# A change to a kernel

A Trainium2 kernel in raw Bass. Each change is traced through the code before it is run; then its result is given, and at the end why.

## The inputs

From the reference program:

~~~python
D_MODEL = 1024
BATCH = 1
SEQ = 256
DEPTH = 2
GRID_W = 64
CTX_LEN = 256
N_MIXERS = 3
MIX_CONV = 0
MIX_ATTN = 1
MIX_MLSTM = 2
NORM_EPS = 1e-6
FFN_HIDDEN = 2816
CONV_WIDTH = 3
ATTN_HEAD_DIM = 128
ATTN_Q_HEADS = D_MODEL // ATTN_HEAD_DIM
ATTN_KV_HEADS = 2
ATTN_GROUP = ATTN_Q_HEADS // ATTN_KV_HEADS
ATTN_Q_DIM = ATTN_Q_HEADS * ATTN_HEAD_DIM
ATTN_KV_DIM = ATTN_KV_HEADS * ATTN_HEAD_DIM
ATTN_QKV_DIM = ATTN_Q_DIM + 2 * ATTN_KV_DIM
Q_BLOCK = 128
ROPE_THETA = 10000.0
MLSTM_HEADS = 4
MLSTM_DV = D_MODEL // MLSTM_HEADS
MLSTM_DK = MLSTM_DV // 2
MLSTM_CHUNK = 64
MLSTM_KD = MLSTM_HEADS * MLSTM_DK
MLSTM_N_GATES = 4 * MLSTM_HEADS
MLSTM_KVG_DIM = MLSTM_KD + D_MODEL + MLSTM_N_GATES
MLSTM_IN_DIM = MLSTM_KVG_DIM + MLSTM_KD + D_MODEL
N_MEM = 256
D_MIX = D_MODEL
SB_HEADS = 8
SB_HEAD_DIM = (D_MIX // 2) // SB_HEADS
SB_WIDTH = SB_HEADS * SB_HEAD_DIM
SB_BLOCK = 128
RET_HEADS = 4
RET_HEAD_DIM = (D_MIX // 2) // RET_HEADS
RET_WIDTH = RET_HEADS * RET_HEAD_DIM
def setup_inputs(seed=0):
    out = dict(first_inputs(seed))
    for name, value in second_inputs(seed + 1).items():
        if name != "x":
            out[name + "_2"] = value
    return out
def setup_inputs(seed=0):
    import zlib
    import numpy as np
    out = dict(_drawn_inputs(seed))
    spreads = {}
    factors = {'attn_q_g': 6.551,
     'attn_k_g': 6.704,
     'mix_norm_2': 3.548,
     'sb_norm_2': 4.801,
     'ret_norm_2': 5.603,
     'xa_norm_2': 8.0,
     'mem_norm_2': 7.642,
     'peer_norm_2': 8.139,
     'final_norm_2': 32.161}
    for name, (base, spread) in spreads.items():
        noise = np.random.default_rng([zlib.crc32(name.encode()), seed]).standard_normal(out[name].shape)
        drawn = base * np.exp(spread * noise) if base else spread * noise
        out[name] = jnp.asarray(drawn.astype(out[name].dtype))
    for name, factor in factors.items():
        out[name] = (out[name] * factor).astype(out[name].dtype)
    return out
~~~

## The kernel

This version passes the check below. Parts that the changes do not touch are left out, as marked.

~~~python
from contextlib import ExitStack, contextmanager
import numpy as np
P = 128
D = 1024
KD = D // P
TOK = 256
F = 2816
KF = F // P
SLOTS = 4
MOD_UNITS = 144
MOD_TILE = [3, 0, 4, 5, 1, 6, 2, 7]
MOD_BY_PE, MOD_BY_DVE = (1, 4, 6), (0, 2, 3, 5, 7)
EARLY = 2 * KD
LATE_PAIRS = (MOD_UNITS - EARLY) // 2
# ... lines 15 to 22 left out
HD = 128
QH, KVH = 8, 2
SBH, SBD = 8, 64
RH = 4
XH = 4
PH, PK, NK = 8, 16, 128
SPAN = 384
CTX, LAT = slice(0, TOK), slice(TOK, 2 * TOK)
# ... lines 31 to 46 left out
LAYER_VECS = 40
# ... lines 48 to 64 left out
    def next(self, k=1):
        self.n += k
        return self.at(self.n)
# ... lines 68 to 84 left out
def two_blocks(nc, io):
# ... lines 86 to 90 left out
    with ctx:
        def sb(name, cols, dt=f32):
# ... lines 93 to 105 left out
        layer_vecs = sb("layer_vecs", LAYER_VECS)
# ... lines 107 to 119 left out
            def take(self, name, cols, dt=f32, **dims):
                start, self.at = self.at, self.at + cols
                assert self.at <= self.end, (name, self.at - self.end)
                tile = nc.alloc_sbuf_tensor_at(name, [P, cols], dt, offset=region + 4 * start)[:, :]
                if dims:
                    (k, n), = dims.items()
                    tile = tile.rearrange(f"p ({k} t) -> p {k} t", **{k: n})
                return tile
# ... lines 128 to 134 left out
        def arena(first=0):
            return Area(arena_at + first, arena_cols - first)
# ... lines 137 to 141 left out
        x1 = area.take("x1", KD * 512, k=KD)
        h1 = area.take("h1", KD * 512, k=KD)
        squares1 = h1
# ... lines 145 to 169 left out
        av = area.take("av", 4 * 256, c=4)
        area.at += AHEAD
        ao_hi = area.take("ao_hi", QH * TOK, f32r, k=QH)
        ao_lo = area.take("ao_lo", QH * TOK, f32r, k=QH)
        area = arena()
        x2 = area.take("x2", KD * TOK, k=KD)
        h2 = area.take("h2", KD * TOK, k=KD)
        squares2 = h2
        squares0 = arena(KD * TOK * 3).take("squares0", KD * TOK, k=KD)
        area.at += AHEAD
        mixed_hi = area.take("mixed_hi", KD * TOK, f32r, k=KD)
        mixed_lo = area.take("mixed_lo", KD * TOK, f32r, k=KD)
# ... lines 182 to 192 left out
        stick = area.take("stick", SBH * SPAN)
        decayed = area.take("decayed", RH * SPAN)
        heads_o = area.take("heads_o", 4 * TOK, c=4)
# ... lines 196 to 202 stand in the diff
        x_k = arena(base).take("x_k", KD * TOK, k=KD)
        x_v = arena(z_at).take("x_v", 2 * D, s=2)
        area = arena(z_at + SBH * SPAN)
        x_q = area.take("x_q", KD * TOK, k=KD)
        area.at += AHEAD
        x_o_hi = area.take("x_o_hi", KD * TOK, f32r, k=KD)
        x_o_lo = area.take("x_o_lo", KD * TOK, f32r, k=KD)
        area = arena(base)
# ... lines 211 to 230 left out
        h2_hi = h2_area.take("h2_hi", KD * TOK, f32r, k=KD)
        h2_lo = h2_area.take("h2_lo", KD * TOK, f32r, k=KD)
# ... lines 233 to 260 left out
        after = P * len(MIX_CONSTS)
# ... lines 262 to 266 left out
        ps = [ps_pairs[n // 2][:, n % 2 * 512:(n % 2 + 1) * 512] for n in range(8)]
# ... lines 268 to 272 left out
        def by_halves(tile):
            return tile.rearrange("p (a t) -> p a t", a=2)
        def unpaired(bank):
# ... lines 276 to 283 stand in the diff
        def gain_col(layer, sub, tile, stream):
            c = ((layer * 3 + sub) * KD + tile) * 2 + stream
            return gain[:, c:c + 1]
# ... lines 287 to 291 left out
        unit_used = sem("unit_used")
        for name in [
# ... lines 294 to 299 left out
            "split",
# ... lines 301 to 326 left out
        S = sems
# ... lines 328 to 331 left out
        def _(sp):
# ... lines 333 to 364 left out
            sp.dma_start(x1[:, :, CTX], io["ctx"]).then_inc(x_loaded, 16)
            sp.dma_start(x1[:, :, LAT], io["x"]).then_inc(x_loaded, 16)
# ... lines 367 to 378 left out
            for n in range(4):
# ... lines 380 to 385 left out
                for half in range(2):
                    begun = SLOTS if n == half == 0 else 0
# ... lines 388 to 390 left out
            for layer in range(LAYERS):
# ... lines 392 to 401 left out
                def acts_load(pair, slot, stored=1):
                    if stored:
                        sp.wait_ge(S[f"spilled{slot}"], spilled[slot].next(16 * stored))
                    sp.dma_start(acts_in[:, 2 * slot:2 * slot + 2, :], acts_dram[pair]).then_inc(S[f"acts_back{slot}"], 16)
# ... lines 406 to 423 left out
            for half, ready in enumerate(("left_ready", "right_ready")):
                sp.wait_ge(S[ready], 2)
# ... lines 426 to 454 left out
        def _(pe):
# ... lines 456 to 458 left out
            def take():
                slot = unit.n % SLOTS
                pe.wait_ge(S["low_ready"], unit.next())
                return [part[:, slot * UNIT:(slot + 1) * UNIT] for part in (high, low)]
# ... lines 463 to 466 left out
            def paired3(out, a, b, start, stop, **more):
                return product3(pairs_of(out), a, [in_pairs(part) for part in b], start, stop, **more)
# ... lines 469 to 488 left out
            def pair(hi, lo):
                return lambda k: (hi[:, k, :], lo[:, k, :])
            def pair_rows(hi, lo):
                return lambda k, s: (hi[:, k, s * P:(s + 1) * P], lo[:, k, s * P:(s + 1) * P])
            def wait(name, k=1):
                pe.wait_ge(S[name], T[name].next(k))
# ... lines 495 to 526 left out
            def project_first(outs, rhs, per_tile=1):
                w = [take() for _ in outs]
                def parts(n, k):
                    return [part[:, k * P:(k + 1) * P] for part in w[n]], [in_pairs(part) for part in rhs[n](k)]
                banks = [pairs_of(out) for out in outs]
                for k in range(KD // 2):
                    wait("normed", per_tile)
# ... lines 534 to 537 left out
                    wait("split")
# ... lines 539 to 541 left out
                T["normed"].next(per_tile * (KD - KD // 2))
                for n in range(len(outs)):
                    for k in range(KD // 2, KD):
                        if n == 0:
                            wait("split")
# ... lines 547 to 566 left out
            def down_tiles(cols):
# ... lines 568 to 571 left out
                rhs = pair(up_hi, up_lo) if t == 512 else pair(up3_hi, up3_lo)
                def tile(o, ready=None):
                    wait("residual_added")
                    for k0, nk in DOWN:
                        project(ps[4 + o % 2][:, 0:t], rhs, nk, k0, HALF, ready)
                for o in range(4):
                    tile(o, None if o else hidden_tile)
# ... lines 579 to 587 stand in the diff
            def project_couple(outs, rhs, ready):
                w = [take() for _ in outs]
                def tiles(n, ks):
                    for k in ks:
                        if n == 0:
                            ready(k)
                        mm = paired3(outs[n], [part[:, k * P:(k + 1) * P] for part in w[n]], rhs(k), k == 0, k == KD - 1)
                    return mm
                for n in range(len(outs)):
                    tiles(n, range(KD - 1))
                for n in range(len(outs)):
                    tiles(n, (KD - 1,)).then_inc(unit_used, 1)
            def to_sbuf(n, rhs, t, fresh=False, rows=0, between=None, ready=None):
# ... lines 601 to 607 left out
                for u in range(4 * fresh, n):
                    if u >= 4:
                        pe.wait_ge(S["evacuated"], T["evacuated"].at(first + u - 3))
                    if not ready or u >= 2:
# ... lines 612 to 620 left out
            def scores(items, q, k, nk, keys):
                def score(n):
                    h, qt = items[n]
                    for j in range(nk):
# ... lines 625 to 631 stand in the diff
                    for kt in range(key_tiles):
                        mm = pe.transpose(ps[2 + n % 2][:, kt * P:(kt + 1) * P], probs[:, n % 2, kt * P:(kt + 1) * P], ident)
                    mm.then_inc(S["flipped"], 1)
                def weigh_values(n):
                    h = items[n][0]
                    wait("flip_copied")
                    if n >= 2:
                        wait("split")
                    for o in range(n_out):
                        for kt in range(key_tiles):
                            mm = pe.matmul(ps[4 + n % 2][:, o * P:(o + 1) * P], v(h, o, kt),
                                           probs_t[:, n % 2, kt * P:(kt + 1) * P], start=(kt == 0),
                                           stop=(kt == key_tiles - 1))
                    mm.then_inc(S["pv_ready"], 1)
                count = len(items)
                for n in range(count + 3):
                    if scored <= n < count:
# ... lines 649 to 654 stand in the diff
            wait("ones_ready")
            pe.wait_ge(cond_loaded, 32)
            for s in range(2):
                for half in range(2):
                    col = s * D + half * 512
                    mm = pe.matmul(ps[2 + 2 * s + half][:, :], ones_row, cond_row[:, col:col + 512], start=True, stop=True)
# ... lines 661 to 758 left out
            project_rows([ps[2 + s][:, 0:KVH * HD] for s in range(4)], pair_rows(h1_hi, h1_lo), KVH * HD, between=last_queries)
            T["evacuated"].next(4)
            wait("head_ready", 2)
            items = [(h, qt) for h in range(QH) for qt in range(2)]
            score = scores(items, lambda h, j, qt: q_heads[:, h, qt * P:(qt + 1) * P], lambda h, j: qk[:, 4 + h // 4, :], 1, 512)
# ... lines 764 to 772 stand in the diff
            def layer_sums():
                wait("gathered")
                pe.wait_ge(S["squared"], T["squared"].value())
# ... lines 776 to 780 left out
            for layer in range(LAYERS):
                def tile_scaled(k):
                    wait("normed")
                    wait("split")
                def between_first(u, first):
                    if u == 1:
                        layer_sums()
                    if u == 2:
                        norm_scale(whole, alone=False)
# ... lines 790 to 799 left out
                def memory_keys(c, bank):
                    project(ps[bank][:, 0:TOK], pair(mem_hi, mem_lo))
# ... lines 802 to 805 left out
                def memory_values(half, banks):
                    project_rows([ps[n][:, :] for n in banks], pair_rows(mem_hi, mem_lo), 512)
                    T["evacuated"].next(2)
                wait("mix_loaded", 16)
                for hd in range(SBH):
                    if hd >= 4:
                        wait("z_copied")
                    part = slice(hd % 2 * SBD, (hd % 2 + 1) * SBD)
                    q, k = sb_q[part, hd // 2, :], sb_k[part, hd // 2, :]
# ... lines 815 to 821 stand in the diff
                wait("z_copied", 4)
                for hd in range(SBH):
                    wait("stick_in")
# ... lines 825 to 895 left out
                out_tiles(pair(mixed_hi, mixed_lo), TOK, gained=True)
                items = [(hd, qt) for hd in range(XH) for qt in range(2)]
                score = scores(items, lambda hd, j, qt: x_q[:, 2 * hd + j, qt * P:(qt + 1) * P],
                               lambda hd, j: x_k[:, 2 * hd + j, :], 2, TOK)
                def between_queries(u, first):
                    if u == 4:
                        norm_sums(squares2, whole, alone=False)
                    if u >= 5:
                        pe.wait_ge(S["evacuated"], T["evacuated"].at(first + u))
# ... lines 905 to 913 stand in the diff
                for u in range(4):
                    for c in query_tiles(u):
                        if c == 15:
                            wait("tile_low", KD)
                        if c >= 4:
                            pe.wait_ge(S["split"], T["split"].at(split + c - 3))
# ... lines 920 to 923 left out
                    if u == 0:
                        norm_sums(squares2, whole, alone=False)
                    pe.wait_ge(S["split"], T["split"].at(split + 4 * u + 4))
# ... lines 927 to 1008 left out
        def _(act):
            T = tallies()
            all_t = list(T.values())
            def wait(name, k=1):
                act.wait_ge(S[name], T[name].next(k))
# ... lines 1014 to 1034 left out
            def residual_squares(x, sq, cols, units, table=True, gained=None):
                if table:
                    act.preload_act_table_set("sqrt_and_others")
                for o in range(KD):
                    first = x is x1 and o == KD - 1
                    used(units - first)
                    T["residual_added"].next()
                    act.wait_ge(S["residual_added"], T["residual_added"].value(2))
                    if gained:
                        hi, gain_at = gained
                        act.activation(hi[:, o, :], x[:, o, :], ACT.Copy, scale=gain_at(o))                            .then_inc(S["normed"], 1)
                    square(x, sq, o, cols, ps[7][:, TOK:2 * TOK] if sq is squares2 else None)
# ... lines 1047 to 1051 left out
            def shift(layer, sub, streams):
                wait("vectors_ready")
                for k in range(KD):
                    for cols, stream in streams:
                        wait("scaled")
# ... lines 1057 to 1066 stand in the diff
            def late_load(slot, pair):
                act.wait_ge(S["late_used"], T["late_used"].value(1))
                act.dma_start(late_raw[:, slot * 2 * UNIT:(slot + 1) * 2 * UNIT], io["mod_late"][pair])\
                    .then_inc(S[f"late_full{slot}"], 16)
            def activate_tiles(n, func, t, late=None, last=False):
                def tile(f, pair):
                    wait("unit_used")
                    wait("product_ready")
                    act.activation(by_halves(act_out[:, f % 2, 0:t]), unpaired(ps[f % 2][:, 0:t]), func).then_inc(S["activated"], 1)
                    if pair is not None:
                        late_load((late + f + 1) % 2, pair + 1)
# ... lines 1078 to 1086 left out
            def to_sbuf(outs, func=ACT.Copy, first=0):
                for u, out in enumerate(outs, first):
                    wait("unit_used")
                    act.activation(by_halves(out), unpaired(ps[u % 4][:, 0:out.shape[-1]]), func).then_inc(S["evacuated"], 1)
                    refill()
            def rows_to_sbuf(outs, units, bank=0):
                used(units)
                for s, out in enumerate(outs):
                    act.activation(out, ps[bank + s][:, 0:out.shape[-1]], ACT.Copy).then_inc(S["evacuated"], 1)
            def softmax_heads(items, scale, keys, out, n_out, ahead=None):
                def flip(n):
                    wait("flipped")
                    act.activation(probs_t[:, n % 2, 0:keys], ps[2 + n % 2][:, 0:keys], ACT.Copy)\
                        .then_inc(S["flip_copied"], 1)
                def result(n):
                    wait("pv_ready")
                    act.activation(out(*items[n]), ps[4 + n % 2][:, 0:n_out * P].rearrange("p (o t) -> p o t", o=n_out),
                                   ACT.Copy).then_inc(S["o_copied"], 1)
                def exponentials(n):
                    wait("max_ready")
                    act.activation(probs[:, n % 2, 0:keys], score_bank(n)[:, 0:keys], ACT.Exp,
                                   bias=stats[:, 2 + n % 2:3 + n % 2], scale=scale(n),
                                   accum_out=stats[:, 4 + n % 2:5 + n % 2]).then_inc(S["exp_ready"], 1)
                count = len(items)
                if ahead:
                    exponentials(0)
                    ahead()
                for n in range(count + 3):
                    if n >= 3:
                        result(n - 3)
                    if 2 <= n < count + 2:
                        flip(n - 2)
                    if n < count and not (ahead and n == 0):
                        exponentials(n)
# ... lines 1121 to 1130 left out
            act.activation(sum_row, ps[7][0:1, :], ACT.Copy).then_inc(S["row_kept"], 1)
# ... lines 1132 to 1137 left out
            two, one = [(CTX, 1), (LAT, 0)], [(LAT, 0)]
# ... lines 1139 to 1161 left out
            def heads_to_sbuf(parts, first):
                for u, (out, squared) in enumerate(parts):
# ... lines 1164 to 1166 left out
                    act.activation(by_halves(squared), bank, ACT.Square).then_inc(S["evacuated"], 1)
# ... lines 1168 to 1180 left out
            for s in range(4):
                act.activation(av[:, s, :], ps[2 + s][:, 0:KVH * HD], ACT.Copy).then_inc(S["evacuated"], 1)
            T["evacuated"].next(14)
            softmax_heads([(h, qt) for h in range(QH) for qt in range(2)], lambda n: head_inverse[:, 8 + n:9 + n], 512,
                          lambda h, qt: ao_hi[:, h:h + 1, qt * P:(qt + 1) * P], 1)
            residual_squares(x1, squares1, LAT, 1)
            act.wait_ge(loaded, 32)
            ffn(1, 2, LAT, one, (None, None), x2, squares0, (h2_hi, lambda k: vecs2[:, k:k + 1]))
            whole = slice(0, TOK)
            for layer in range(LAYERS):
                used(2)
                roots(whole)
                act.dma_start(mem_raw, io["mem"]).then_inc(S["mem_loaded"], 16)
                act.dma_start(tables_m, io["tables_m"]).then_inc(S["mix_loaded"], 16)
                used(6)
                wait("mem_loaded", 16)
                squares(mem_raw, mem_squares, whole, ps[7][:, TOK:2 * TOK])
# ... lines 1198 to 1204 stand in the diff
                    used(1)
                    wait("evacuated")
                    act.activation(r_g[:, c, :], r_g[:, c, :], ACT.Silu).then_inc(S["gate_ready"], 1)
                act.preload_act_table_set("natural_log_exp_and_others")
                for hd in range(SBH):
                    wait("z_ready")
                    act.activation(z[:, hd * SPAN:(hd + 1) * SPAN], ps[hd % 4][:, 0:SPAN], ACT.Copy, scale=SBD ** -0.5)\
                        .then_inc(S["z_copied"], 1)
                for half in range(2):
                    wait("z_copied", 4)
                    part = slice(half * 4 * SPAN, (half + 1) * 4 * SPAN)
                    act.activation(soft[:, part], z[:, part], ACT.Abs).then_inc(S["act_step"], 1)
                    wait("act_step")
                    act.activation(soft[:, part], soft[:, part], ACT.Exp, scale=-1.0).then_inc(S["act_step"], 1)
                    wait("act_step")
                    act.activation(soft[:, part], soft[:, part], ACT.Ln, bias=1.0).then_inc(S["soft_ready"], 1)
                def memory_keys(c, bank):
                    wait("unit_used")
                    act.activation(by_halves(x_k[:, c, :]), unpaired(ps[bank][:, 0:TOK]), ACT.Copy).then_inc(S["evacuated"], 1)
# ... lines 1224 to 1231 left out
                for hd in range(SBH):
                    wait("stick_arg")
                    part = stick[:, hd * SPAN:(hd + 1) * SPAN]
                    act.activation(part, part, ACT.Relu, scale=-1.0).then_inc(S["act_step"], 1)
                    wait("act_step")
                    act.activation(part, part, ACT.Exp, scale=-1.0).then_inc(S["stick_exp"], 1)
# ... lines 1238 to 1267 left out
                residual_squares(x2, squares2, whole, 1, table=False, gained=(h2_hi, layer_gain(16)))
                to_sbuf([x_q[:, c, :] for c in range(5)])
                roots(whole)
# ... lines 1271 to 1273 left out
                def last_queries():
                    wait("unit_used")
                    act.activation(by_halves(x_q[:, KD - 1, :]), unpaired(ps[(KD - 1) % 4][:, 0:TOK]), ACT.Copy)\
                        .then_inc(S["evacuated"], 1)
                    refill()
                softmax_heads([(hd, qt) for hd in range(XH) for qt in range(2)], lambda n: query_scale[:, n % 2:n % 2 + 1], TOK,
                              lambda hd, qt: x_o_hi[:, 2 * hd:2 * hd + 2, qt * P:(qt + 1) * P], 2, last_queries)
                residual_squares(x2, squares2, whole, 1, gained=(mixed_hi, layer_gain(32)))
# ... lines 1282 to 1288 stand in the diff
                        wait("unit_used")
                        act.activation(by_halves(p_q_hi[:, c, :]), unpaired(ps[c % 4][:, 0:TOK]), ACT.Copy)\
                            .then_inc(S["evacuated"], 1)
# ... lines 1292 to 1295 left out
                    if u == 0:
                        roots(whole)
                        wait("key_scale")
                    wait("unit_used")
                    for s in range(2):
                        act.activation(scores[:, s, 4 * u:4 * u + 4, :],
                                       ps[key_bank(u) + s][:, :].rearrange("p (c k) -> p c k", c=4), ACT.Copy,
# ... lines 1303 to 1314 left out
                def spill(j, pair):
                    act.wait_ge(S["gelu_done"], T["gelu_done"].value())
                    act.dma_start(acts_dram[pair], acts_out[:, j % 4 - 1:j % 4 + 1, :]).then_inc(S[f"spilled{j // 2 % 2}"], 16)
# ... lines 1318 to 1333 left out
                for a, out in ((2, gates_of), (0, picked[:, 1, :]), (1, picked[:, 0, :])):
                    wait("choice_flipped")
                    act.activation(out, ps[4 + a][:, 0:TOK], ACT.Copy).then_inc(S["picked_ready"], 1)
                def keep_spread(g, first):
                    wait("spread")
                    sums = ps_pairs[1 + g % 2][:, :].rearrange("p (q n a) -> p a n q", q=SPREAD, a=2)
                    act.activation(weight_of[:, :, bass.ds(first, SPREAD)], sums[:, 0], ACT.Copy).then_inc(S["spread_kept"], 1)
# ... lines 1341 to 1353 left out
                act.dma_start(x2, x2_dram).then_inc(S["x2_back"], 16)
# ... lines 1355 to 1366 left out
                act.activation(y_rows[:, 1, 0:512], ps[6][:, :], ACT.Copy).then_inc(S["rows_copied"], 1)
                refill()
                for b in range(4):
                    T["residual_added"].next()
                    act.wait_ge(S["residual_added"], T["residual_added"].value(2))
                    for k in (2 * b, 2 * b + 1):
                        act.activation(h2_hi[:, k, :], x2[:, k, :], ACT.Copy,
                                       scale=vecs2[:, LAYER_VECS + k:LAYER_VECS + k + 1])\
                            .then_inc(S["normed"], 1)
# ... lines 1376 to 1395 left out
        def _(dve):
            T = tallies()
            all_t = list(T.values())
            def wait(name, k=1):
                dve.wait_ge(S[name], T[name].next(k))
# ... lines 1401 to 1410 left out
            def norm(x, h, cols, gains, done, split=None, inverted=False, last_low=False, kept_low=False):
# ... lines 1412 to 1416 left out
                for k in range(KD):
                    if last_low and k == 1:
                        low_parts(1)
                    for c, g in gains(k):
                        dve.scalar_tensor_tensor(out=h[:, k, c], in0=x[:, k, c], scalar=g,
                                                 in1=ps[7][:, c.start - cols.start:c.stop - cols.start],
                                                 op0=ALU.mult, op1=ALU.mult).then_inc(S[done], 1)
# ... lines 1424 to 1427 left out
            def gather(sq, k, cols, part=None):
                wait("squared")
                if 1 <= k < KD - 1:
                    settle()
                    old = sq[:, 0, cols] if part is None else part
# ... lines 1433 to 1437 left out
            def lower(lo, whole, hi):
                return dve.tensor_tensor(lo, whole, hi.bitcast(f32), ALU.subtract)
            def low_parts(units):
                for _ in range(units):
# ... lines 1442 to 1444 left out
                    lower(low[:, col], raw[:, col], high[:, col]).then_inc(S["low_ready"], 1)
            def product_tiles(n, t, split=True, late=None):
# ... lines 1447 to 1451 left out
                def products(f, j):
                    wait("unit_used", 2)
                    wait("activated")
                    a, b = by_halves(act_out[:, f % 2, 0:t]), unpaired(ps[2 + f % 2][:, 0:t])
                    if not split:
                        dve.tensor_tensor(by_halves(conv_in[:, j, :]), a, b, ALU.mult).then_inc(S["product_ready"], 1)
                        return
                    hi, lo = (up_hi, up_lo) if t == 512 else (up3_hi, up3_lo)
                    mark(dve.tensor_tensor(by_halves(hi[:, j, :]), a, b, ALU.mult))
                    mark(dve.tensor_tensor(by_halves(product[:, f % 2, 0:t]), a, b, ALU.mult))
                    settle()
                    lower(lo[:, j, :], product[:, f % 2, 0:t], hi[:, j, :]).then_inc(S["product_ready"], 1)
                is_late = late is not None
                with repeat(dve, n // 4, all_t, {"unit_used": 8, "activated": 4, "dve_step": 8 * split + 4 * is_late,
                                                 "high_ready": 8, "late_full0": 32 * is_late, "late_full1": 32 * is_late,
                                                 "late_used": 16 * is_late}) as i:
                    for f in range(4):
# ... lines 1469 to 1482 stand in the diff
            def add_down(layer, sub, streams):
                with repeat(dve, KD // 4, all_t, {"unit_used": 8, "high_ready": 8}) as i:
                    for o in range(4):
                        wait("unit_used", 2)
                        add_tile(o % 2, i * 4 + o, layer, sub, streams)
                        low_parts(2)
            def add_down_late(layer, sub, streams):
                pair = LATE_PAIRS - 1
                for o in range(KD):
                    wait("unit_used", 2)
                    add_tile(o % 2, o, layer, sub, streams)
                    low_parts(2)
                    if o == 0:
                        late_begin(pair % 2)
                    if 1 <= o <= 4:
                        late_sum(pair % 2, (o - 1) // 2, (o - 1) % 2)
                    if o == 5:
                        late_end(pair)
            def lower_gained(k, x, parts, scale):
# ... lines 1502 to 1513 stand in the diff
                        dve.wait_ge(S["residual_added"], T["residual_added"].value(o + 3))
                        lower_gained(o, x[:, o, :], gained, vecs2[:, o:o + 1])
                    if not gained or o == KD - 1:
                        low_parts(units - (then is not None and o == KD - 1))
                    gather(sq, o, cols if x is x1 else slice(0, TOK))
# ... lines 1519 to 1528 left out
            def late_end(pair):
                dve.wait_ge(S["late_used"], T["late_used"].value(1))
                c = pair * 4 + 2 * EARLY
                mark(dve.tensor_tensor(mod[:, bass.ds(c, 4)], mod_sums[:, 0, 0:4], vecs[:, bass.ds(c + V_MODB, 4)], ALU.add))
                settle()
            def late_sums(slot, pair):
                late_begin(slot)
                for u in range(2):
# ... lines 1537 to 1546 stand in the diff
                    wait("normed")
                    dve.scalar_tensor_tensor(out=by_halves(parts[1][:, o, :]), in0=total,
                                             scalar=layer_vecs[:, first + o:first + o + 1],
                                             in1=by_halves(parts[0][:, o, :].bitcast(f32)), op0=ALU.mult, op1=ALU.subtract)\
                        .then_inc(S["split"], 1)
                    if o:
                        gather(squares2, o - 1, whole, ps[7][:, TOK:2 * TOK])
                gather(squares2, KD - 1, whole)
                own_residual(KD)
            def softmax_heads(count, scale, keys, parts, n_out):
                def top_of(n):
                    wait("score_ready")
                    mark(dve.tensor_reduce(stats[:, n % 2:n % 2 + 1], score_bank(n)[:, 0:keys], AX.X, ALU.max, negate=True))
                    settle()
                    dve.tensor_scalar(stats[:, 2 + n % 2:3 + n % 2], stats[:, n % 2:n % 2 + 1], scale(n), None, ALU.mult)\
                        .then_inc(S["max_ready"], 1)
                def lower_result(n):
                    wait("o_copied")
                    hi, lo = parts(n)
                    lower(lo, ps[4 + n % 2][:, 0:n_out * P].rearrange("p (o t) -> p o t", o=n_out), hi)\
                        .then_inc(S["split"], 1)
                def normalise(n):
                    wait("exp_ready")
                    mark(dve.reciprocal(stats[:, 6 + n % 2:7 + n % 2], stats[:, 4 + n % 2:5 + n % 2]))
                    settle()
                    dve.tensor_scalar(probs[:, n % 2, 0:keys], probs[:, n % 2, 0:keys], stats[:, 6 + n % 2:7 + n % 2],
                                      None, ALU.mult).then_inc(S["prob_ready"], 1)
                for n in range(count + 3):
                    if n < count:
                        top_of(n)
                    if 1 <= n <= count:
                        normalise(n - 1)
                    if n >= 3:
                        lower_result(n - 3)
# ... lines 1581 to 1589 left out
            for half in range(2):
                c = 16 * half
                units = list(enumerate(MOD_BY_DVE))
# ... lines 1593 to 1630 left out
            two, one = [(CTX, 1), (LAT, 0)], [(LAT, 0)]
            def modulated(layer, sub, cols, streams, **first):
                def split(k):
                    for c, stream in streams:
                        wait("normed")
                        hi, lo = (h1_hi[:, k, c], h1_lo[:, k, c]) if len(streams) == 2 else (h3_hi[:, k, :], h3_lo[:, k, :])
                        ins = dve.scalar_tensor_tensor(out=lo, in0=h1[:, k, c], scalar=mod_col(layer, sub, 0, k, stream),
                                                       in1=hi.bitcast(f32), op0=ALU.add, op1=ALU.subtract)
                    ins.then_inc(S["split"], 1)
# ... lines 1640 to 1681 left out
            for k in range(KD):
# ... lines 1683 to 1686 left out
                lower(up_lo[:, k, :], conv_in[:, k, :], up_hi[:, k, :]).then_inc(S["conv_done"], 1)
# ... lines 1688 to 1701 left out
            def turn_queries(c, bank):
                part, tmp = q_heads[:, 2 * c:2 * c + 2, :], with_sin[:, c % 2]
# ... lines 1704 to 1708 left out
                dve.tensor_tensor(part, part, tmp, ALU.add).then_inc(S["head_ready"], 1)
            def turn_keys(bank):
                part, tmp = qk[:, 4:6, LAT], qk_squares[:, 4, :].rearrange("p (g t) -> p g t", g=2)
# ... lines 1712 to 1715 left out
                dve.tensor_tensor(part, part, tmp, ALU.add).then_inc(S["head_ready"], 1)
# ... lines 1717 to 1737 left out
            mark(dve.tensor_scalar(head_inverse[:, 8:24], head_inverse[:, 8:24], HD ** -0.5, None, ALU.mult))
            settle()
            low_parts(1)
            T["unit_used"].next(12)
            softmax_heads(16, lambda n: head_inverse[:, 8 + n:9 + n], 512, lambda n: [part[:, n // 2:n // 2 + 1, n % 2 * P:(n % 2 + 1) * P]
# ... lines 1743 to 1749 stand in the diff
            whole = slice(0, TOK)
            def plain(x, parts, first, h=h2):
                def split(k):
                    wait("normed")
                    lower(parts[1][:, k, :], h[:, k, :], parts[0][:, k, :]).then_inc(S["split"], 1)
                T["scaled"].next(KD)
                norm(x, h, whole, lambda k: [(whole, layer_vecs[:, first + k:first + k + 1])], "scaled", split)
            for layer in range(LAYERS):
                mark(dve.tensor_copy(layer_vecs[:, :], vecs2[:, layer * LAYER_VECS:(layer + 1) * LAYER_VECS]))
# ... lines 1759 to 1789 left out
                for k in range(KD):
                    gather(mem_squares, k, whole, ps[7][:, TOK:2 * TOK])
# ... lines 1792 to 1800 left out
                for c in range(4, 8):
                    turned_tile(c)
                wait("scale_ready")
# ... lines 1804 to 1816 stand in the diff
                T["squared"].next(2)
                T["unit_used"].next(16)
                wait("z_copied", SBH)
# ... lines 1820 to 1823 left out
                for half in range(2):
                    wait("soft_ready")
                    part = slice(half * 4 * SPAN, (half + 1) * 4 * SPAN)
                    mark(dve.scalar_tensor_tensor(out=soft[:, part], in0=stick[:, part], scalar=-1.0, in1=soft[:, part],
# ... lines 1828 to 1875 left out
                for rounded in (True, False):
                    for c in range(4):
                        mark(dve.tensor_tensor(mixed_hi[:, 4 + c, :] if rounded else in_bank(ret_banks, c),
                                               in_bank(ret_banks, c), r_g[:, c, :], ALU.mult))
                settle()
                for c in range(4):
                    ins = lower(mixed_lo[:, 4 + c, :], in_bank(ret_banks, c), mixed_hi[:, 4 + c, :])
                ins.then_inc(S["mixed_ready"], 1)
                add_gained((h2_hi, h2_lo), 16)
                wait("rooted")
                mark(dve.reciprocal(query_scale, roots_of[:, 0:2]))
                settle()
                mark(dve.tensor_scalar(query_scale, query_scale, 256 ** -0.5, None, ALU.mult))
                settle()
# ... lines 1890 to 1896 stand in the diff
                T["evacuated"].next(24)
                def split_query(c):
                    dve.wait_ge(S["evacuated"], T["evacuated"].at(evacuated + tile_out(c)))
                    lower(by_halves(p_q_lo[:, c, :]), unpaired(ps[c % 4][:, 0:TOK]), by_halves(p_q_hi[:, c, :]))\
# ... lines 1901 to 1907 stand in the diff
                        for c in (between or {}).get(next(step), ()):
                            split_query(c)
                        settle()
# ... lines 1911 to 1936 left out
                for c in range(4, 8):
                    split_query(c)
                    if c > 4:
                        tile_low(2 * c - 10)
# ... lines 1941 to 1947 stand in the diff
                tile_low(7)
                T["tile_low"].next(2)
                T["scaled"].next(KD)
# ... lines 1951 to 1960 left out
                halves_p, half_i = [part.rearrange("p (g a k) -> p g a k", a=2, k=PK) for part in (top_p, top_f)]
# ... lines 1962 to 1988 left out
                total = stats[:, 16:32]
# ... lines 1990 to 2032 left out
                def weigh(m, j):
# ... lines 2034 to 2039 left out
                    lower(weighed_lo[:, b, :], weighed[:, b, :], weighed_hi[:, b, :]).then_inc(S["weighted"], 1)
# ... lines 2041 to 2070 left out
                for b in range(4):
                    wait("rows_flipped")
                    dve.tensor_tensor(x2[:, 2 * b:2 * b + 2, :], ps[b][:, :].rearrange("p (k t) -> p k t", k=2),
                                      x2[:, 2 * b:2 * b + 2, :], ALU.add).then_inc(S["residual_added"], 1)
# ... lines 2075 to 2117 left out
def constant_columns():
    i = np.arange(P)
    one = {
# ... lines 2121 to 2239 left out
~~~

## The check

Each version is built for the chip and then run in the instruction-level simulator with its race detector on. The run must end, and the outputs must be finite and agree with the reference within bounds. A version can fail by a data race, a semaphore race, a deadlock, NaN or inf, wrong values, a read of memory that it has not written, or a refusal by the build. The simulator fills memory that was never written with NaN and refuses most reads of bytes that still belong to an earlier tile.

## Change 1, to the kernel above

~~~diff
--- before.py
+++ after.py
@@ -196,7 +196,6 @@
         turned = area.take("turned", 4 * 512)
         tables_m = area.take("tables_m", MIX_COLS)
         mem_raw = arena(KD * TOK * 2).take("mem_raw", KD * TOK, k=KD)
-        mem = arena(KD * TOK * 3).take("mem", KD * TOK, k=KD)
         mem_squares = turned.rearrange("p (k t) -> p k t", k=KD)
         mem_hi = Area(acts_at, ACTS).take("mem_hi", KD * TOK, f32r, k=KD)
         mem_lo = Area(0, HOT).take("mem_lo", KD * TOK, f32r, k=KD)
@@ -276,8 +275,12 @@
             return bank.rearrange("p (t a) -> p a t", a=2)
         def key_bank(u):
             return 6 if u == 3 else 4
+        def scaled_tile_of(k):
+            return ps[6 + k % 2][:, k % 2 * TOK:(k % 2 + 1) * TOK]
         def score_bank(n):
             return ps[(0, 1, 6)[n % 3]]
+        def first_out(count):
+            return score_bank(count - 3), score_bank(count - 2)
         def mod_col(layer, sub, kind, tile, stream, n=1):
             c = ((layer * 9 + sub * 3 + kind) * KD + tile) * 2 + stream
             return mod[:, c:c + n]
@@ -579,9 +582,22 @@
                 with repeat(pe, KD // 4 - 1, all_t, {"unit_used": 8, "residual_added": 4}):
                     for o in range(4):
                         tile(o)
-            def out_tiles(rhs, n, ready=None, gained=False):
+            def first_tiles(rhs, banks):
+                w = {}
+                def part(o, tiles):
+                    if o not in w:
+                        w[o] = take()
+                    for k in tiles:
+                        mm = paired3(banks[o][:, 0:TOK], [part[:, k * P:(k + 1) * P] for part in w[o]], rhs(k), k == 0,
+                                     k == KD - 1)
+                    return mm
+                return part
+            def out_tiles(rhs, n, ready=None, gained=False, begun=None, left=0):
                 for o in range(KD):
                     wait("residual_added")
+                    if begun and o < 2:
+                        begun(o, range(KD - left, KD)).then_inc(unit_used, 1)
+                        continue
                     if gained and o >= 2:
                         pe.wait_ge(S["split"], T["split"].value(o - 1))
                     project(ps[4 + o % 2][:, 0:n], rhs, ready=None if o else ready)
@@ -625,7 +641,7 @@
                         mm = pe.matmul(score_bank(n)[:, 0:keys], q(h, j, qt), k(h, j), start=(j == 0), stop=(j == nk - 1))
                     mm.then_inc(S["score_ready"], 1)
                 return score
-            def softmax_heads(items, score, scored, v, n_out, keys):
+            def softmax_heads(items, score, scored, v, n_out, keys, begin):
                 key_tiles = keys // P
                 def flip(n):
                     wait("prob_ready")
@@ -649,6 +665,8 @@
                         score(n)
                     if n >= 3:
                         weigh_values(n - 3)
+                    if count <= n < count + 2:
+                        begin(n - count)
                     if 2 <= n < count + 2:
                         flip(n - 2)
                 wait("split", 2)
@@ -764,9 +782,11 @@
             for n in range(2):
                 score(n)
             pe.wait_ge(S["evacuated"], T["evacuated"].value())
+            begun = first_tiles(pair(ao_hi, ao_lo), first_out(len(items)))
             softmax_heads(items, score, 2,
-                          lambda h, o, kt: av[:, kt, h // 4 * HD:(h // 4 + 1) * HD], 1, 512)
-            out_tiles(pair(ao_hi, ao_lo), TOK)
+                          lambda h, o, kt: av[:, kt, h // 4 * HD:(h // 4 + 1) * HD], 1, 512,
+                          lambda o: begun(o, range(KD - 2)))
+            out_tiles(pair(ao_hi, ao_lo), TOK, begun=begun, left=2)
             ffn(LAT)
             whole = slice(0, TOK)
             T["squared"].next(KD)
@@ -815,7 +835,7 @@
                     pe.matmul(ps[hd % 4][:, 0:TOK], k[:, 0:P], q, start=True, stop=True)
                     pe.matmul(ps[hd % 4][:, TOK:SPAN], k[:, P:TOK], q[:, P:TOK], start=True, stop=True)\
                         .then_inc(S["z_ready"], 1)
-                wait("split", KD)
+                wait("tile_low", KD)
                 T["normed"].next(KD)
                 for c in range(3):
                     memory_keys(c, 4 + c)
@@ -905,9 +925,11 @@
                         score(u - 5)
                 to_sbuf(8, h, TOK, between=between_queries, ready=tile_scaled)
                 pe.wait_ge(S["evacuated"], T["evacuated"].value())
+                begun = first_tiles(pair(x_o_hi, x_o_lo), first_out(len(items)))
                 softmax_heads(items, score, 3,
-                              lambda hd, o, kt: x_v[:, kt, (2 * hd + o) * P:(2 * hd + o + 1) * P], 2, TOK)
-                out_tiles(pair(x_o_hi, x_o_lo), TOK, gained=True)
+                              lambda hd, o, kt: x_v[:, kt, (2 * hd + o) * P:(2 * hd + o + 1) * P], 2, TOK,
+                              lambda o: begun(o, range(KD // 2)))
+                out_tiles(pair(x_o_hi, x_o_lo), TOK, gained=True, begun=begun, left=KD // 2)
                 scaled_x = pair(mixed_hi, mixed_lo)
                 pe.wait_ge(S["evacuated"], T["evacuated"].value())
                 evacuated, split = T["evacuated"].n, T["split"].n + KD
@@ -1057,10 +1079,10 @@
                         out = h1_hi[:, k, cols] if len(streams) == 2 else h3_hi[:, k, :]
                         act.activation(out, h1[:, k, cols], ACT.Identity,
                                        bias=mod_col(layer, sub, 0, k, stream)).then_inc(S["normed"], 1)
-            def high_of(hi, whole=h2):
+            def high_of(hi, whole):
                 for k in range(KD):
                     wait("scaled")
-                    act.activation(hi[:, k, :], whole[:, k, :], ACT.Copy).then_inc(S["normed"], 1)
+                    act.activation(hi[:, k, :], whole(k), ACT.Copy).then_inc(S["normed"], 1)
             def down_units(n):
                 with repeat(act, n // 8, all_t, {"unit_used": 8}):
                     used(8)
@@ -1198,7 +1220,7 @@
                 used(4)
                 roots(whole)
                 used(8)
-                high_of(mem_hi, mem)
+                high_of(mem_hi, scaled_tile_of)
                 used(4)
                 T["evacuated"].next(20)
                 for c in range(4):
@@ -1282,7 +1304,7 @@
                 act.dma_start(x2_dram, x2).then_inc(S["x2_stored"], 16)
                 def tile_high(k):
                     wait("scaled")
-                    act.activation(h2_hi[:, k, :], ps[6 + k % 2][:, k % 2 * TOK:(k % 2 + 1) * TOK], ACT.Copy)\
+                    act.activation(h2_hi[:, k, :], scaled_tile_of(k), ACT.Copy)\
                         .then_inc(S["tile_high"], 1)
                 for u in range(4):
                     for c in query_tiles(u):
@@ -1469,14 +1491,14 @@
                         tile(f, i * 4 + f)
                 for f in range(n % 4):
                     tile(f, n // 4 * 4 + f)
-            def add_tile(o, j, layer, sub, streams, x=x1):
+            def add_tile(o, j, layer, sub, streams, x=x1, banks=ps[4:6]):
                 for n, (c, stream) in enumerate(streams):
                     col = ((layer * 9 + sub * 3 + 2) * KD) * 2 + stream
                     out, old = x1[:, j, c] if x is x1 else x[:, j, :], x1[:, j, c]
                     if len(streams) == 2:
                         bank = unpaired(ps[4 + o][:, :])[:, n, :]
                     else:
-                        bank, out, old = unpaired(ps[4 + o][:, 0:TOK]), by_halves(out), by_halves(old)
+                        bank, out, old = unpaired(banks[o][:, 0:TOK]), by_halves(out), by_halves(old)
                     ins = dve.scalar_tensor_tensor(out=out, in0=bank, scalar=mod[:, bass.ds(j * 2 + col, 1)], in1=old,
                                                    op0=ALU.mult, op1=ALU.add)
                 ins.then_inc(S["residual_added"], 1)
@@ -1502,12 +1524,12 @@
                 wait("normed")
                 dve.scalar_tensor_tensor(out=parts[1][:, k, :], in0=x, scalar=scale, in1=parts[0][:, k, :].bitcast(f32),
                                          op0=ALU.mult, op1=ALU.subtract).then_inc(S["split"], 1)
-            def add_last(layer, sub, cols, streams, units, x=x1, sq=squares1, gained=None, then=None):
+            def add_last(layer, sub, cols, streams, units, x=x1, sq=squares1, gained=None, then=None, first=ps[4:6]):
                 for o in range(KD):
                     if then and o == KD - 1:
                         make_gain(*then)
                     wait("unit_used", units)
-                    add_tile(o % 2, o, layer, sub, streams, x)
+                    add_tile(o % 2, o, layer, sub, streams, x, first if o < 2 else ps[4:6])
                     if gained and o < KD - 1:
                         low_parts(units)
                     if gained:
@@ -1537,10 +1559,10 @@
                     for stream in range(2):
                         late_sum(slot, u, stream)
                 late_end(pair)
-            def add_gained(parts, first):
+            def add_gained(parts, first, begun=ps[4:6]):
                 for o in range(KD):
                     wait("unit_used")
-                    total = unpaired(ps[4 + o % 2][:, 0:TOK])
+                    total = unpaired((begun if o < 2 else ps[4:6])[o % 2][:, 0:TOK])
                     mark(dve.tensor_tensor(total, total, by_halves(x2[:, o, :]), ALU.add))
                     settle()
                     dve.tensor_copy(by_halves(x2[:, o, :]), total).then_inc(S["residual_added"], 1)
@@ -1743,7 +1765,7 @@
                                                           for part in (ao_hi, ao_lo)], 1)
             T["evacuated"].next(14)
             T["head_summed"].next(2)
-            add_last(1, 1, LAT, one, 1, then=(1, 2))
+            add_last(1, 1, LAT, one, 1, then=(1, 2), first=first_out(16))
             own_residual(KD)
             ffn(1, 2, LAT, one, (None, None), x2, squares0, (h2_hi, h2_lo), kept_low=True)
             assert T["high_ready"].n == UNITS_1 + SLOTS
@@ -1804,13 +1826,16 @@
                 T["scaled"].next(KD)
                 def mem_low(k):
                     wait("normed")
-                    lower(mem_lo[:, k, :], mem[:, k, :], mem_hi[:, k, :]).then_inc(S["split"], 1)
+                    lower(mem_lo[:, k, :], scaled_tile_of(k), mem_hi[:, k, :]).then_inc(S["tile_low"], 1)
                 for k in range(KD):
-                    dve.scalar_tensor_tensor(out=mem[:, k, :], in0=mem_raw[:, k, :], scalar=layer_vecs[:, 24 + k:25 + k],
+                    if k >= 2:
+                        wait("tile_low")
+                    dve.scalar_tensor_tensor(out=scaled_tile_of(k), in0=mem_raw[:, k, :], scalar=layer_vecs[:, 24 + k:25 + k],
                                              in1=ps[7][:, 0:TOK], op0=ALU.mult, op1=ALU.mult).then_inc(S["scaled"], 1)
                     if k:
                         mem_low(k - 1)
                 mem_low(KD - 1)
+                T["tile_low"].next(2)
                 scaled_rows([r_v[:, s, :] for s in range(2)], 4)
                 for c in range(4):
                     scaled_tile(r_g[:, c, :], c)
@@ -1890,7 +1915,7 @@
                 T["unit_used"].next(8)
                 softmax_heads(8, lambda n: query_scale[:, n % 2:n % 2 + 1], TOK, lambda n: [part[:, n // 2 * 2:n // 2 * 2 + 2, n % 2 * P:(n % 2 + 1) * P]
                                                               for part in (x_o_hi, x_o_lo)], 2)
-                add_gained((mixed_hi, mixed_lo), 32)
+                add_gained((mixed_hi, mixed_lo), 32, first_out(8))
                 T["evacuated"].next(24 + 20)
                 T["unit_used"].next(20)
                 evacuated = T["evacuated"].n
@@ -1901,7 +1926,7 @@
                         .then_inc(S["split"], 1)
                 def tile_low(k):
                     wait("tile_high")
-                    lower(h2_lo[:, k, :], ps[6 + k % 2][:, k % 2 * TOK:(k % 2 + 1) * TOK], h2_hi[:, k, :]).then_inc(S["tile_low"], 1)
+                    lower(h2_lo[:, k, :], scaled_tile_of(k), h2_hi[:, k, :]).then_inc(S["tile_low"], 1)
                 def best_16(values, src, where, groups, between=None):
                     step = iter(range(5))
                     def end():
@@ -1941,7 +1966,7 @@
                         tile_low(2 * c - 9)
                         wait("tile_low", 2)
                     for k in range(2 * c - 8, 2 * c - 6):
-                        dve.scalar_tensor_tensor(out=ps[6 + k % 2][:, k % 2 * TOK:(k % 2 + 1) * TOK], in0=x2[:, k, :],
+                        dve.scalar_tensor_tensor(out=scaled_tile_of(k), in0=x2[:, k, :],
                                                  scalar=layer_vecs[:, 32 + k:33 + k], in1=ps[7][:, 0:TOK],
                                                  op0=ALU.mult, op1=ALU.mult).then_inc(S["scaled"], 1)
                 tile_low(6)
~~~

### Trace

1. The diff, hunk by hunk.
- SBUF tile `mem` is removed.
- New helpers: `scaled_tile_of(k)` gives `ps[6][:, 0:256]` for even k and `ps[7][:, 256:512]` for odd k. `first_out(count)` gives score banks count-3 and count-2.
- PE `first_tiles` and `out_tiles(begun, left)`: output tiles 0 and 1 are split in two parts, in the `first_out` banks. Touches `take()`, `low_ready`, `unit_used`.
- PE `softmax_heads` calls `begin(n - count)` at n = count and count+1.
- Attention call: k = 0..5 early, `left=2`, reading `ao_hi/ao_lo`.
- PE waits `tile_low` in place of `split` before `memory_keys`.
- Cross attention call: k = 0..3 early, `left=4`, reading `x_o_hi/x_o_lo`.
- ACT `high_of` reads `scaled_tile_of(k)`; `tile_high` is a rename.
- DVE `add_tile`, `add_last`, `add_gained` take the first two banks as an argument.
- DVE memory norm writes `scaled_tile_of(k)`; `mem_low` increments `tile_low`; a new wait for k >= 2; `T["tile_low"].next(2)`.
- The last two hunks are renames.

2. Banks of the early tiles. `score_bank(n)` is `ps[(0, 1, 6)[n % 3]]`. For count 16: items 13 and 14 give ps[1] and ps[6]. For count 8: items 5 and 6 give ps[6] and ps[0]. DVE calls `first_out(16)` and `first_out(8)`, so both sides name the same banks.

3. Are those banks free? The readers of score bank m are DVE `top_of(m)` and ACT `exponentials(m)`. The exponential waits `max_ready`, `normalise(m)` waits `exp_ready`, and by the printed increments `prob_ready` m+1 therefore follows both reads. The loop order is `weigh_values(n-3)`, `begin`, `flip(n-2)`. At n = count PE has passed `wait("prob_ready")` in flip(count-3) at trip count-1, so bank count-3 is free. At n = count+1 flip(count-2) is behind, so bank count-2 is free. The last item sits in ps[0] (item 15) or ps[1] (item 7), neither of them written early.

4. Are the early operands written? `weigh_values(m)` has `if n >= 2: wait("split")`, so after it items 0..m-2 have hi and lo stored; `lower_result` waits `o_copied` before incrementing `split`. At n = count, m = count-3 and items 0..count-5 are complete. Attention: items 0..11, heads 0..5, both query halves, and `range(KD - 2)` reads k = 0..5. Cross attention: items 0..3, heads 0 and 1, tiles `2*hd:2*hd+2` = 0..3, and `range(KD // 2)` reads 0..3. Both fit exactly. The remaining k follow `wait("split", 2)`: 14 + 2 = 16 and 6 + 2 = 8 increments.

5. Accumulation groups. `k == 0` starts, `k == KD - 1` stops. Between the parts PE writes transposes to ps[2], ps[3] and values to ps[4], ps[5]. The Trainium skill, page "PSUM — Partial Sum Buffer", states that a first matmul clears the written-bits of its own bank only, so the groups in ps[1]/ps[6] and ps[6]/ps[0] keep their bits.

6. Weight slots. `take()` runs twice earlier than before, at `unit.next()` +1 and +2 of four slots. Both `unit_used` increments still come in order o = 0, 1, one each, as `project` gave for units = 1. The `low_parts` calls before DVE's softmax are partly left out; if they ran fewer than two units ahead, PE would wait on `low_ready` for ever. `project_couple` and `project_first` take several units before any `unit_used`, which suggests a lead of several slots, but the deciding lines are not printed.

7. Later reuse. Tile o = 2 goes to ps[4] after `wait("residual_added")` and, when gained, `T["split"].value(o - 1)`; these waits are unchanged and ps[4], ps[5] were drained by `wait("split", 2)`. In the gained case the last reader of an early bank is the `scalar_tensor_tensor` with `in0=total` that increments `split`; the wait at o = 3 covers two such increments, before PE's queries reuse ps[0]. The next writer of ps[6] is not printed.

8. Memory norm, slot reuse on DVE. Order: scale(0), scale(1), low(0), wait, scale(2), low(1), wait, scale(3), ... scale(7), low(6), low(7). The wait at k asks for k-1 increments: k = 2 needs low(0), k = 7 needs low(5). `mem_low(k)` waits `normed`, which ACT raises after reading slot k. So scale(k) overwrites its slot only after both readers of k-2. Six waits plus `next(2)` match eight increments. PE's `wait("tile_low", KD)` takes eight; the eight `split` increments and their wait leave together. PE also has `wait("tile_low", KD)` at c == 15, so each layer totals 16 on PE and DVE.

9. Memory norm, bank sharing between engines. Every scale(k) has `in1=ps[7][:, 0:TOK]`, so DVE reads bank 7 on each k. ACT's `high_of` reads `ps[7][:, 256:512]` for odd k, after `wait("scaled")` for k+1 increments. What separates ACT's read of tile 1 from DVE's scale(2)? Scale(2) stands behind `wait("normed")` for tile 0 and `wait("tile_low")` for low(0). Neither depends on ACT's copy of tile 1; that is awaited only in low(1), after scale(2). ACT's copy 1 needs only scale(1). So ACT reads ps[7] columns 256..511 while DVE reads ps[7] columns 0..255, on all 128 partitions, with no semaphore between them. The same holds for k = 3 with scale(4) and k = 5 with scale(6). The Trainium skill, page "PSUM — Partial Sum Buffer", states that two engines on one bank and quadrant collide even read against read and on disjoint columns, and that guarding must go by bank.

10. Why the PEER loop with the same slots differs. There the writes come in pairs, `range(2*c - 8, 2*c - 6)`, behind `wait("tile_low", 2)`, which covers both ACT reads of the previous pair. Within a pair ACT reads ps[6] while DVE writes the odd tile in ps[7]; ACT reaches ps[7] only after that write, and the next DVE access to ps[7] is `tile_low` behind `wait("tile_high")`. The memory loop steps singly and lacks that cover. Bank 6 is ordered in the new loop: ACT's copy 2 follows scale(2), low(2) follows the copy, scale(4) follows low(2).

11. Operand legality. Scale(k) has one PSUM tensor input and an fp32 PSUM output; `lower` has one PSUM input. SBUF use shrinks. Earlier users of ps[6] and of the `mem_squares` partial sum in `ps[7][:, TOK:2*TOK]` precede `wait("scale_ready")` through lines left out.

12. Weighing. The early tiles close in steps 2 to 5, and semaphore counts agree in step 8. The possible `low_ready` stall of step 6 rests on unseen lines. The unordered pair of step 9, ACT's copy of tile 1 against DVE's scale(2) in bank 7 of layer 0, follows from printed lines on every schedule. The forecast is a PSUM bank conflict there; the doubt is whether the detector counts two reads on disjoint columns.

Verdict before the run: it fails with a data race (chance of passing: 27 in 100).

### Result

The version failed with a data race.

~~~text
PsumBankConflict: PSUM bank conflict (core 0): DVE READ(bank3) and the earlier Activation READ(bank3) both use PSUM bank 7, partitions 0-31, and nothing orders them: the earlier instruction is Activation instruction #790 and engine DVE is only synchronized with Activation instructions through #789.
Prior Instruction I-19596 : ACT Activation wait:S[scaled]>=90 out=[dt.float32r@mem_hi_96_set+256:[[2048, 128], [1, 256]]] in=[dt.float32@bank3_set+768:[[1024, 128], [1, 256]], 0, 1, 0] func=ActivationFunctionType.Copy  update:S[normed]++1
Current Instruction I-25793 : DVE TensorScalarPtr wait:S[tile_low]>=1 out=[dt.float32@bank3_set:[[1024, 128], [1, 256]]] in=[dt.float32@mem_raw_95_set+512:[[2048, 128], [1, 256]], dt.float32@layer_vecs_set+26:[[40, 128], [1, 1]], dt.float32@bank3_set+512:[[1024, 128], [1, 256]]] op0=AluOpType.mult reverse0=False op1=AluOpType.mult reverse1=False apply_transpose=False is_tensor_scalar_addr=False is_scalar_tensor_tensor=True is_tensor_tensor_scan=False negate_second_output=False  update:S[scaled]++1
~~~

## Trying a fix

Step 9 found it: Activation #790, writing `mem_hi+256`, is the copy of tile 1, while DVE, ordered only through #789, starts scale(2) on `S[tile_low]>=1`. The repair must put `mem_low(1)` and its `normed` wait before scale(2), and likewise for each later pair.

~~~diff
--- before.py
+++ after.py
@@ -1829,11 +1829,11 @@
                     lower(mem_lo[:, k, :], scaled_tile_of(k), mem_hi[:, k, :]).then_inc(S["tile_low"], 1)
                 for k in range(KD):
-                    if k >= 2:
-                        wait("tile_low")
+                    if k and k % 2 == 0:
+                        wait("tile_low", 2)
                     dve.scalar_tensor_tensor(out=scaled_tile_of(k), in0=mem_raw[:, k, :], scalar=layer_vecs[:, 24 + k:25 + k],
                                              in1=ps[7][:, 0:TOK], op0=ALU.mult, op1=ALU.mult).then_inc(S["scaled"], 1)
-                    if k:
+                    if k % 2:
                         mem_low(k - 1)
-                mem_low(KD - 1)
+                        mem_low(k)
                 T["tile_low"].next(2)
                 scaled_rows([r_v[:, s, :] for s in range(2)], 4)
~~~

Each even scale from 2 now follows both copies and both subtractions of the previous pair. Within a pair ACT reads bank 6 while DVE uses bank 7, and reaches bank 7 only after the odd scale. Three waits of two plus `next(2)` still count eight. No wait asks for a later increment. The remaining risk is a fault that this one hid, such as the weight units or bank 6 in cross attention; the printed lines there look sound. Chance of passing: 85 in 100.

The patched version passed the check.

The run confirms that the paired order and its counts pass the whole check; the patched version was not run on a chip. The patch cures the fault: each even scale from 2 on now follows ACT's odd copy before it. It gives up the overlap of that copy with the next even scale, which was the fault itself, and that of ACT's next even copy with the odd `mem_low` before it, and keeps the rest of the change. The try says that the repair must put `mem_low(1)` before scale(2); only the wait for ACT's copy of tile 1 has to stand there, since both `mem_low(1)` and scale(2) run on DVE. The printed lines show no other place to mend.

## Why change 1 failed

The rule is in the message and in the Trainium skill, page "PSUM — Partial Sum Buffer": two engines on one bank and quadrant must be ordered, even two reads of disjoint columns. That page reports error status 1004 and mostly wrong read data, so a chip is harmed when the two overlap. Before the change ACT read `mem` in SBUF, so its copies never touched bank 7.

The trace in hindsight. Step 9 decided it and named the reported pair. Step 11 says SBUF use shrinks; that holds for the live tiles only, because `mem` lay on the same columns, `arena(KD * TOK * 3)`, as `squares0`, which stays, so the reserved span does not shrink. The message settles step 12's doubt: two reads on disjoint columns count. Step 6 rested on left-out `low_parts` lines, and steps 7 and 11 on unprinted users of ps[6] and ps[7]; the patched version passed the whole check, so neither a stall nor a conflict arose there. The pairs at k = 3 and k = 5 went unreported, the run having stopped; the patched version orders them too.

To carry over. When an intermediate moves from SBUF into half of a PSUM bank, list every access of every engine to that whole bank, reads of other columns included, and find what orders each cross-engine pair that shares a 32-partition quadrant. A wait that protects reuse of the slot need not cover the other half of the bank.
